# A change to a kernel

A Trainium2 kernel in Tile for eight cores. Each change is traced through the code before it is run; then its result is given, and at the end why.

## The inputs

From the reference program:

~~~python
D_MODEL = 2048
BATCH = 1
SEQ = 512
DEPTH = 1
HEAD_DIM = 64
FOX_HEADS = 8
SWA_HEADS = 8
SWA_KV_HEADS = 2
MOBA_HEADS = 8
FOX_WIDTH = FOX_HEADS * HEAD_DIM
SWA_WIDTH = SWA_HEADS * HEAD_DIM
SWA_KV_WIDTH = SWA_KV_HEADS * HEAD_DIM
MOBA_WIDTH = MOBA_HEADS * HEAD_DIM
Q_BLOCK = 128
SWA_WINDOW = 128
MOBA_BLOCK = 256
MOBA_TOPK = 3
MOBA_Q_CHUNK = 64
DEEPNORM_ALPHA = (2.0 * DEPTH) ** 0.25
DEEPNORM_BETA = (8.0 * DEPTH) ** -0.25
LN_EPS = 1e-5
FORGET_BIAS_INIT = 2.0
NEG_INF = -1e30
IN_SEGMENTS = (
    ("fox_q", FOX_WIDTH), ("fox_k", FOX_WIDTH), ("fox_v", FOX_WIDTH), ("fox_z", FOX_WIDTH), ("fox_f", FOX_HEADS),
    ("swa_q", SWA_WIDTH), ("swa_k", SWA_KV_WIDTH), ("swa_v", SWA_KV_WIDTH), ("swa_z", SWA_WIDTH),
    ("moba_q", MOBA_WIDTH), ("moba_k", MOBA_WIDTH), ("moba_v", MOBA_WIDTH), ("moba_z", MOBA_WIDTH),
    ("gate_fox", D_MODEL), ("gate_swa", D_MODEL), ("gate_moba", D_MODEL),
)
N_IN = sum(size for _, size in IN_SEGMENTS)
def setup_float32(seed: int = 0) -> dict:
    key = jax.random.key(0)
    ks = jax.random.split(key, 11)
    f32 = jnp.float32
    x = jax.random.normal(ks[0], (BATCH, SEQ, D_MODEL), f32)
    col_scale = jnp.concatenate([jnp.full((size,), DEEPNORM_BETA if name.endswith("_v") else 1.0, f32)
                                 for name, size in IN_SEGMENTS])
    forget_offset = jnp.concatenate([jnp.full((size,), FORGET_BIAS_INIT if name == "fox_f" else 0.0, f32)
                                     for name, size in IN_SEGMENTS])
    w_in = jax.random.normal(ks[1], (DEPTH, D_MODEL, N_IN), f32) * (D_MODEL ** -0.5) * col_scale
    b_in = 0.02 * jax.random.normal(ks[2], (DEPTH, N_IN), f32) + forget_offset
    swa_sinks = 0.5 * jax.random.normal(ks[3], (DEPTH, SWA_HEADS), f32)
    w_branch_fox = jax.random.normal(ks[4], (DEPTH, FOX_WIDTH, D_MODEL), f32) * (FOX_WIDTH ** -0.5) * DEEPNORM_BETA
    w_branch_swa = jax.random.normal(ks[5], (DEPTH, SWA_WIDTH, D_MODEL), f32) * (SWA_WIDTH ** -0.5) * DEEPNORM_BETA
    w_branch_moba = jax.random.normal(ks[6], (DEPTH, MOBA_WIDTH, D_MODEL), f32) * (MOBA_WIDTH ** -0.5) * DEEPNORM_BETA
    w_out = jax.random.normal(ks[7], (DEPTH, D_MODEL, D_MODEL), f32) * (D_MODEL ** -0.5) * DEEPNORM_BETA
    ln_gain = 1.0 + 0.02 * jax.random.normal(ks[8], (DEPTH, D_MODEL), f32)
    ln_bias = 0.02 * jax.random.normal(ks[9], (DEPTH, D_MODEL), f32)
    return {"x": x, "w_in": w_in, "b_in": b_in, "swa_sinks": swa_sinks,
            "w_branch_fox": w_branch_fox, "w_branch_swa": w_branch_swa, "w_branch_moba": w_branch_moba,
            "w_out": w_out, "ln_gain": ln_gain, "ln_bias": ln_bias}
def setup_float32(seed=0):
    import zlib
    import numpy as np
    out = dict(_drawn_inputs(seed))
    spreads = {}
    factors = {'b_in': 3.101,
     'swa_sinks': 8.0,
     'w_branch_swa': 3.345,
     'w_branch_moba': 2.983,
     'ln_gain': 8.207,
     'ln_bias': 7.974,
     'w_branch_fox': 5.018}
    for name, (base, spread) in spreads.items():
        noise = np.random.default_rng([zlib.crc32(name.encode()), seed]).standard_normal(out[name].shape)
        drawn = base * np.exp(spread * noise) if base else spread * noise
        out[name] = __import__('jax').numpy.asarray(drawn.astype(out[name].dtype))
    for name, factor in factors.items():
        out[name] = (out[name] * factor).astype(out[name].dtype)
    return out
def setup_inputs():
    return {k: jnp.asarray(v).astype(jnp.bfloat16) for k, v in setup_float32(0).items()}
~~~

## The kernel

This version passes the check below.

~~~python
import numpy as np
import concourse.bass as bass
from concourse import mybir
F32 = mybir.dt.float32
BF = mybir.dt.bfloat16
A = mybir.AluOpType
AF = mybir.ActivationFunctionType
D = 2048
S = 512
NK = 16
ALPHA = 2.0 ** 0.25
EPS = 1e-5
NEG = -1e30
GROUPS = [list(range(8))]
def input_shard_spec():
    return {}
def kernel(tc, ins, outs):
    nc = tc.nc
    x = ins["x"][0]
    w = ins["w_in"][0]
    b_in = ins["b_in"]
    out = outs[0][0]
    wkp = w.rearrange("(k p) n -> p k n", p=128)
    per_core = np.zeros((8, 8), np.float32)
    for c in range(8):
        per_core[c, 0] = 2.0 ** -(c + 1)
        per_core[c, 1] = NEG if c % 4 == 0 else 0.0
        per_core[c, 2:6] = [2.0 ** -(4 * (c // 4) + i + 1) for i in range(4)]
    per_core = nc.inline_tensor(per_core, name="per_core_tab")
    with tc.sbuf_pool(name="sb", bufs=1) as sb, tc.psum_pool(name="ps", bufs=1) as psp:
        BUFS = {"g": 2, "t": 3, "x": 2, "o": 1}
        def ps(tag, shape=(128, 512), dt=F32, name="bank"):
            return psp.tile(list(shape), dt, tag=tag, name=name, bufs=BUFS[tag])
        xs = [sb.tile([128, 4, 512], BF, name=f"xs{c}", tag=f"xs{c}") for c in range(4)]
        xT = sb.tile([128, NK, 128 + S], BF, name="xT")
        W = sb.tile([128, NK, 3, 2, 64], BF, name="W", tag="big16")
        Wvf = sb.tile([128, NK, 129], BF, name="Wvf")
        Wsq = [sb.tile([128, 4, 2, 256], BF, name=f"Wsq{c}", tag=f"wsq{c}") for c in range(4)]
        Wkv = sb.tile([128, NK, 128], BF, name="Wkv")
        Wg = sb.tile([128, NK, 3, 256], BF, name="Wg")
        Wb = sb.tile([128, 8, 256], BF, name="Wb")
        Wbs = sb.tile([128, 4, 256], BF, name="Wbs")
        Wo = sb.tile([128, 2, D], BF, name="Wo")
        still = sb.tile([128, 512], BF, name="still")
        nc.vector.memset(still[:], 0.0)
        idle = ps("o", name="idle")
        def warm(n):
            for _ in range(n):
                nc.tensor.matmul(idle[:], lhsT=still[:, 0:128], rhs=still[:], start=True, stop=True)
        warm(6)
        xv = x.rearrange("(t p) d -> p t d", p=128)
        def load_x(c, h, eng):
            cs = slice((c * 2 + h) * 256, (c * 2 + h + 1) * 256)
            eng.dma_start(out=xs[c][:, :, h * 256:h * 256 + 256], in_=xv[:, :, cs])
        load_x(0, 0, nc.sync)
        load_x(0, 1, nc.scalar)
        pid = nc.partition_id()
        grp = pid // 4
        blk_n = pid % 4
        ident = sb.tile([128, 128], BF, name="ident")
        nc.gpsimd.memset(ident[:], 0.0)
        nc.gpsimd.affine_select(out=ident[:], in_=ident[:], compare_op=A.not_equal, fill=1.0, base=0,
                                pattern=[[-1, 128]], channel_multiplier=1)
        wfox = w[:, 0:2048].rearrange("(k p) (g h d) -> p k g h d", p=128, g=4, h=8)
        wmob = w[:, 3336:5384].rearrange("(k p) (g h d) -> p k g h d", p=128, g=4, h=8)
        me = bass.ds(pid, 1)
        wgv = w[:, 5384:11528].rearrange("(k p) (g n) -> p k g n", p=128, g=3)
        cs = bass.ds(pid * 256, 256)
        def load_gate(g, n=2):
            for c in range(n):
                ks = slice(c * (NK // n), (c + 1) * (NK // n))
                nc.sync.dma_start(out=Wg[:, ks, g], in_=wgv[:, ks, g, cs])
        for c in range(4):
            ks = slice(c * 4, c * 4 + 4)
            if c:
                load_x(c, 0, nc.sync)
                load_x(c, 1, nc.scalar)
            nc.sync.dma_start(out=Wg[:, ks, 0], in_=wgv[:, ks, 0, cs])
            for i, g in enumerate((0, 1, 3)):
                nc.sync.dma_start(out=W[:, ks, i, 0, :], in_=wfox[:, ks, g, me, :])
                nc.scalar.dma_start(out=W[:, ks, i, 1, :], in_=wmob[:, ks, g, me, :])
        for c in range(2):
            ks = slice(c * 8, c * 8 + 8)
            nc.sync.dma_start(out=Wvf[:, ks, 0:64], in_=wfox[:, ks, 2, me, :])
            nc.scalar.dma_start(out=Wvf[:, ks, 64:128], in_=wmob[:, ks, 2, me, :])
        nc.sync.dma_start(out=Wvf[:, :, 128:129], in_=wkp[:, :, bass.ds(pid + 2048, 1)])
        g8 = sb.tile([8, 2, 256], BF, name="g8")
        for i, n in enumerate(("ln_gain", "ln_bias")):
            nc.gpsimd.dma_start(out=g8[:, i, :], in_=ins[n][0].rearrange("(c f) -> c f", c=8))
        spread = sb.tile([8, 128], BF, name="spread")
        nc.gpsimd.memset(spread[:], 0.0)
        sp3 = spread[:].rearrange("p (r c) -> p r c", c=8)
        nc.gpsimd.affine_select(out=sp3, in_=sp3, compare_op=A.not_equal, fill=1.0, base=0,
                                pattern=[[0, 16], [-1, 8]], channel_multiplier=1)
        bT = sb.tile([128, 3], BF, name="bT")
        bv = sb.tile([128, 129], BF, name="bv")
        bsq = sb.tile([128, 2, 2], BF, name="bsq")
        bkv = sb.tile([128, 2], BF, name="bkv")
        bg = sb.tile([128, 3, 2], BF, name="bg")
        pc = sb.tile([128, 8], F32, name="pc")
        sk = sb.tile([128, 4], BF, name="sk")
        bcol = lambda off, n: b_in[0, bass.ds(off, n)].unsqueeze(1)
        brow = lambda off, n: b_in[0, bass.ds(off, n)].partition_broadcast(128)
        for i, (o0, o1) in enumerate([(0, 3336), (512, 3848), (1536, 4872)]):
            nc.gpsimd.dma_start(out=bT[0:64, i:i + 1], in_=bcol(pid * 64 + o0, 64))
            nc.gpsimd.dma_start(out=bT[64:128, i:i + 1], in_=bcol(pid * 64 + o1, 64))
        nc.gpsimd.dma_start(out=bv[:, 0:64], in_=brow(pid * 64 + 1024, 64))
        nc.gpsimd.dma_start(out=bv[:, 64:128], in_=brow(pid * 64 + 4360, 64))
        nc.gpsimd.dma_start(out=bv[:, 128:129], in_=brow(pid + 2048, 1))
        nc.gpsimd.dma_start(out=pc[:], in_=per_core[me, :].squeeze(0).partition_broadcast(128))
        for i, o in enumerate((2056, 2824)):
            nc.gpsimd.dma_start(out=bsq[:, i, :], in_=b_in[0, bass.ds(grp * 256 + o, 256)].rearrange("(m p) -> p m", p=128))
        nc.gpsimd.dma_start(out=bkv[0:64, 0:1], in_=bcol(grp * 64 + 2568, 64))
        nc.gpsimd.dma_start(out=bkv[64:128, 0:1], in_=bcol(grp * 64 + 2568, 64))
        nc.gpsimd.dma_start(out=bkv[64:128, 1:2], in_=bcol(grp * 64 + 2696, 64))
        nc.gpsimd.dma_start(out=sk[:], in_=ins["swa_sinks"][0, bass.ds(grp * 4, 4)].partition_broadcast(128))
        for g in range(3):
            nc.gpsimd.dma_start(out=bg[:, g, :], in_=b_in[0, bass.ds(pid * 256 + 5384 + g * 2048, 256)].rearrange("(m p) -> p m", p=128))
        for c in range(2):
            ks = slice(c * 8, c * 8 + 8)
            for c2 in (2 * c, 2 * c + 1):
                for i, o in enumerate((2056, 2824)):
                    nc.sync.dma_start(out=Wsq[c2][:, :, i, :], in_=wkp[:, c2 * 4:c2 * 4 + 4, bass.ds(grp * 256 + o, 256)])
            for i, o in enumerate((2568, 2696)):
                nc.sync.dma_start(out=Wkv[:, ks, i * 64:i * 64 + 64], in_=wkp[:, ks, bass.ds(grp * 64 + o, 64)])
        load_gate(2)
        load_gate(1)
        hd = "(h d) c -> d h c"
        nc.sync.dma_start(out=Wb[0:64], in_=ins["w_branch_fox"][0].rearrange(hd, d=64)[:, :, cs])
        nc.sync.dma_start(out=Wb[64:128], in_=ins["w_branch_moba"][0].rearrange(hd, d=64)[:, :, cs])
        nc.sync.dma_start(out=Wbs[:], in_=ins["w_branch_swa"][0].rearrange("(t p) c -> p t c", p=128)[:, :, cs])
        nc.sync.dma_start(out=Wo[:], in_=ins["w_out"][0, cs, :].rearrange("(m p) e -> p m e", p=128))
        xr = sb.tile([128, 4, 256], BF, name="xr")
        nc.sync.dma_start(out=xr[:], in_=x.flatten().rearrange("(b s p f) -> s p b f", b=4, s=8, p=128)[me].squeeze(0))
        gb = [sb.tile([128, 256], F32, name=f"gb{i}") for i in range(2)]
        qf = sb.tile([128, 512], BF, name="qf")
        qm = sb.tile([128, 512], BF, name="qm")
        Vf = sb.tile([128, 4, 128], BF, name="Vf")
        Vm = sb.tile([128, 4, 128], BF, name="Vm")
        sq = sb.tile([128, 4, 128], BF, name="sq")
        Vs = sb.tile([128, 2, 2, 128], BF, name="Vs")
        svT = sb.tile([128, 256], BF, name="svT")
        nc.gpsimd.memset(xT[:, :, 0:128], 0.0)
        nc.gpsimd.memset(qf[64:128], 0.0)
        nc.gpsimd.memset(qm[0:64], 0.0)
        nc.gpsimd.memset(Vf[:, :, 64:128], 0.0)
        nc.gpsimd.memset(Vm[:, :, 0:64], 0.0)
        nc.gpsimd.memset(sq[:], 0.0)
        nc.gpsimd.memset(Vs[:], 0.0)
        nc.gpsimd.memset(svT[0:64], 0.0)
        causneg = sb.tile([128, 128], BF, name="causneg")
        nc.gpsimd.memset(causneg[:], 0.0)
        nc.gpsimd.affine_select(out=causneg[:], in_=causneg[:], compare_op=A.is_ge, fill=NEG, base=0,
                                pattern=[[-1, 128]], channel_multiplier=1)
        tri = sb.tile([128, 512], BF, name="tri")
        nc.gpsimd.memset(tri[:], 8.0)
        nc.gpsimd.affine_select(out=tri[:], in_=tri[:], compare_op=A.is_ge, fill=0.0, base=0,
                                pattern=[[1, 512]], channel_multiplier=-1)
        mb = sb.tile([128, 512], F32, name="mb", tag="mb")
        nc.gpsimd.iota(mb[:], pattern=[[8, 512]], base=-8 * 384, channel_multiplier=-8, allow_small_or_imprecise_dtypes=True)
        sd = sb.tile([128, 256], F32, name="sd")
        nc.gpsimd.iota(sd[:], pattern=[[8, 256]], base=-8 * 128, channel_multiplier=-8, allow_small_or_imprecise_dtypes=True)
        smask = sb.tile([128, 256], F32, name="smask")
        nc.gpsimd.memset(smask[:], 0.0)
        nc.gpsimd.affine_select(out=smask[:], in_=smask[:], compare_op=A.is_ge, fill=NEG, base=128,
                                pattern=[[-1, 256]], channel_multiplier=1)
        nc.gpsimd.affine_select(out=smask[:], in_=smask[:], compare_op=A.is_gt, fill=NEG, base=0,
                                pattern=[[1, 256]], channel_multiplier=-1)
        nc.vector.tensor_scalar(out=mb[:], in0=mb[:], scalar1=pc[:, 0:1], scalar2=None, op0=A.mult)
        nc.gpsimd.affine_select(out=mb[:], in_=mb[:], compare_op=A.is_ge, fill=NEG, base=384,
                                pattern=[[-1, 512]], channel_multiplier=1)
        blk = sb.tile([128, 128], F32, name="blk")
        nc.gpsimd.memset(blk[:], -1.0 / D)
        blk3 = blk[:].rearrange("p (r c) -> p r c", c=8)
        nc.gpsimd.affine_select(out=blk3, in_=blk3, compare_op=A.is_ge, fill=0.0, base=0,
                                pattern=[[-8, 16], [0, 8]], channel_multiplier=1)
        nc.gpsimd.affine_select(out=blk3, in_=blk3, compare_op=A.is_ge, fill=0.0, base=7,
                                pattern=[[8, 16], [0, 8]], channel_multiplier=-1)
        one = sb.tile([128, 1], F32, name="one")
        nc.gpsimd.memset(one[:], 1.0)
        eps = sb.tile([128, 2], F32, name="eps")
        nc.gpsimd.memset(eps[:], EPS)
        ida = sb.tile([128, 2, 128], BF, name="ida")
        nc.gpsimd.tensor_scalar(out=ida[:, 0], in0=ident[:], scalar1=ALPHA, scalar2=None, op0=A.mult)
        nc.vector.scalar_tensor_tensor(out=ida[:, 1], in0=ident[:], scalar=ALPHA, in1=ida[:, 0], op0=A.mult, op1=A.subtract)
        bTf = sb.tile([128, 3], F32, name="bTf")
        bh = sb.tile([128, 9], F32, name="bh")
        tg = sb.tile([128, 3, 2, 512], F32, name="tg")
        T = [ps("t", name=f"T{i}") for i in range(3)]
        def flip(k):
            xp = ps("x", [128, 4, 128], BF, name="xp")
            for t in range(4):
                nc.tensor.transpose(xp[:, t, :], xs[k // 4][:, t, k % 4 * 128:k % 4 * 128 + 128], ident[:])
            nc.vector.tensor_copy(xT[:, k, 128:640], xp[:].rearrange("p t f -> p (t f)"))
        def gate(g, m, k0=0, k1=NK, gp=None):
            gp = ps("g", name="gp") if gp is None else gp
            for k in range(k0, k1):
                nc.tensor.matmul(gp[:], lhsT=Wg[:, k, g, m * 128:(m + 1) * 128], rhs=xT[:, k, 128:640], start=k == 0, stop=k == NK - 1)
            if k1 == NK:
                i = 3 + g * 2 + m
                return nc.scalar.activation(tg[:, g, m], gp[:], AF.Tanh, bias=bh[:, i:i + 1], scale=0.5)
        g0 = [ps("g", name=f"g0{m}") for m in range(2)]
        def gates(k):
            if k < NK:
                for m in range(2):
                    gate(0, m, k, k + 1, g0[m])
        flip(0)
        flip(1)
        warm(1)
        gates(0)
        flip(2)
        gates(1)
        for k in range(NK):
            if k == 4:
                gbp = ps("o", [128, 2, 256], name="gbp")
                nc.tensor.matmul(gbp[:], lhsT=spread[:], rhs=g8[:], start=True, stop=True)
                for i in range(2):
                    nc.scalar.copy(gb[i][:], gbp[:, i])
            if k == 11:
                nc.vector.tensor_copy(bTf[:], bT[:])
                nc.vector.tensor_scalar(out=bh[:, 0:1], in0=bT[:, 2:3], scalar1=0.5, scalar2=None, op0=A.mult)
                nc.vector.tensor_scalar(out=bh[:, 1:3], in0=bsq[:, 1, :], scalar1=0.5, scalar2=None, op0=A.mult)
                nc.vector.tensor_scalar(out=bh[:, 3:9], in0=bg[:].rearrange("p a b -> p (a b)"), scalar1=0.5, scalar2=None, op0=A.mult)
            gates(k + 2)
            if k + 3 < NK:
                flip(k + 3)
            for i in range(3):
                nc.tensor.matmul(T[i][:], lhsT=W[:, k, i].rearrange("p a d -> p (a d)"), rhs=xT[:, k, 128:640], start=k == 0, stop=k == NK - 1)
        bsf = sb.tile([128, 6], F32, name="bsf")
        nc.vector.tensor_copy(bsf[:, 0:4], bsq[:].rearrange("p a b -> p (a b)"))
        nc.vector.tensor_copy(bsf[:, 4:5], bkv[:, 0:1])
        nc.vector.tensor_copy(bsf[64:128, 5:6], bkv[64:128, 1:2])
        skf = sb.tile([128, 2, 4], F32, name="skf")
        nc.vector.tensor_copy(skf[:, 0], sk[:])
        nc.vector.tensor_scalar(out=skf[:, 1], in0=sk[:], scalar1=8.0, scalar2=None, op0=A.mult)
        nc.vector.tensor_scalar(out=smask[:, 0:128], in0=smask[:, 0:128], scalar1=pc[:, 1:2], scalar2=None, op0=A.add)
        sbias = sb.tile([128, 4, 256], F32, name="sbias", tag="sbias")
        for i in range(4):
            nc.vector.scalar_tensor_tensor(out=sbias[:, i], in0=sd[:], scalar=pc[:, 2 + i:3 + i], in1=smask[:], op0=A.mult, op1=A.add)
        kT = sb.tile([128, 512], BF, name="kT")
        nc.vector.tensor_scalar(out=qm[64:128], in0=T[0][64:128], scalar1=bTf[64:128, 0:1], scalar2=None, op0=A.add)
        nc.scalar.activation(qf[0:64], T[0][0:64], AF.Identity, bias=bTf[0:64, 0:1])
        nc.vector.tensor_scalar(out=kT[:], in0=T[1][:], scalar1=bTf[:, 1:2], scalar2=None, op0=A.add)
        zt = sb.tile([128, 2, 512], F32, name="zt", tag="zt")
        nc.scalar.activation(zt[:, 0], T[2][:], AF.Tanh, bias=bh[:, 0:1], scale=0.5)
        nc.vector.tensor_scalar(out=zt[:, 1], in0=T[2][:], scalar1=bTf[:, 2:3], scalar2=None, op0=A.add)
        nc.vector.scalar_tensor_tensor(out=zt[:, 0], in0=zt[:, 0], scalar=1.0, in1=zt[:, 1], op0=A.add, op1=A.mult)
        fl = sb.tile([128, 6, 4], F32, name="fl")
        for t in range(4):
            vp = ps("g", [128, 129], name="vp")
            for k in range(NK):
                nc.tensor.matmul(vp[:], lhsT=xT[:, k, 128 + t * 128:256 + t * 128], rhs=Wvf[:, k], start=k == 0, stop=k == NK - 1)
            nc.vector.tensor_tensor(out=Vf[:, t, 0:64], in0=vp[:, 0:64], in1=bv[:, 0:64], op=A.add)
            nc.vector.tensor_tensor(out=Vm[:, t, 64:128], in0=vp[:, 64:128], in1=bv[:, 64:128], op=A.add)
            nc.vector.tensor_tensor(out=fl[:, 0, t:t + 1], in0=vp[:, 128:129], in1=bv[:, 128:129], op=A.add)
        mine = sb.tile([128, 768], BF, name="mine")
        every = sb.tile([128, 8, 768], BF, name="every")
        PTt = sb.tile([128, 2, 4, 512], BF, name="PTf", tag="ptf")
        PTf = {"f": PTt[:, 0], "m": PTt[:, 1]}
        PTs = sb.tile([128, 8, 128], BF, name="PTs")
        xsw = sb.tile([128, NK, 256], BF, name="xsw", tag="xsw")
        def softmax(at, sp, kn, bias, sink=None):
            L = at.tile([128, 512], F32, name="L")
            sm = at.tile([128, 4], F32, name="sm")
            nc.vector.tensor_tensor_reduce(out=L[:, 0:kn], in0=sp, in1=bias, scale=1.0, scalar=-3e38,
                                           op0=A.add, op1=A.max, accum_out=sm[:, 0:1])
            if sink is not None:
                nc.vector.tensor_scalar(out=sm[:, 1:2], in0=sm[:, 0:1], scalar1=sink[1], scalar2=-0.125, op0=A.max, op1=A.mult)
            else:
                nc.vector.tensor_scalar(out=sm[:, 1:2], in0=sm[:, 0:1], scalar1=-0.125, scalar2=None, op0=A.mult)
            P = at.tile([128, 512], BF, name="P")
            nc.scalar.activation(P[:, 0:kn], L[:, 0:kn], AF.Exp, bias=sm[:, 1:2], scale=0.125, accum_out=sm[:, 2:3])
            if sink is not None:
                nc.scalar.activation(sm[:, 3:4], sink[0], AF.Exp, bias=sm[:, 1:2])
                nc.vector.tensor_tensor(out=sm[:, 2:3], in0=sm[:, 2:3], in1=sm[:, 3:4], op=A.add)
            nc.vector.reciprocal(sm[:, 3:4], sm[:, 2:3])
            Pn = at.tile([128, 512], BF, name="Pn")
            nc.vector.tensor_scalar(out=Pn[:, 0:kn], in0=P[:, 0:kn], scalar1=sm[:, 3:4], scalar2=None, op0=A.mult)
            return Pn
        def logits(n, t):
            kn = (t + 1) * 128
            qs = slice(t * 128, kn)
            sp = ps("t", name="sp")
            if n == "f":
                nc.tensor.matmul(sp[:, 0:kn], lhsT=qf[:, qs], rhs=kT[:, 0:kn], start=True, stop=False)
                nc.tensor.matmul(sp[:, kn - 128:kn], lhsT=ident[:], rhs=causneg[:], start=False, stop=True)
            else:
                nc.tensor.matmul(sp[:, 0:kn], lhsT=qm[:, qs], rhs=kT[:, 0:kn], start=True, stop=True)
            return sp
        def attend(at, n, t, sp):
            kn = (t + 1) * 128
            bias = negc[:, 0:kn] if n == "f" else mb[:, 512 - kn:512]
            Pn = softmax(at, sp[:, 0:kn], kn, bias)
            pp = ps("x", [128, 4, 128], BF, name="pp")
            for j in range(t + 1):
                nc.tensor.transpose(pp[:, j], Pn[:, j * 128:kn if j == t else (j + 1) * 128], ident[:])
            nc.vector.tensor_copy(PTf[n][:, 0:t + 1, t * 128:kn], pp[:, 0:t + 1])
        early = [logits("m", t) for t in range(3)]
        negc = sb.tile([128, 512], F32, name="negc", tag="negc")
        with tc.sbuf_pool(name="att", bufs=3) as at:
            for c in range(4):
                nc.gpsimd.tensor_copy(xsw[:, c * 4:c * 4 + 4], xT[:, c * 4:c * 4 + 4, bass.ds(blk_n * 128, 256)])
            sqz = ps("g", [128, 4, 128], name="sqz")
            for i in range(4):
                for k in range(NK):
                    nc.tensor.matmul(sqz[:, i], lhsT=Wsq[k // 4][:, k % 4, i // 2, (i % 2) * 128:(i % 2) * 128 + 128], rhs=xsw[:, k, 128:256], start=k == 0, stop=k == NK - 1)
            skv = ps("g", [128, 256], name="skv")
            for k in range(NK):
                nc.tensor.matmul(skv[:], lhsT=Wkv[:, k], rhs=xsw[:, k], start=k == 0, stop=k == NK - 1)
            zsw = sb.tile([128, 2, 2, 128], F32, name="zsw")
            for j in range(2):
                nc.vector.tensor_scalar(out=sq[0:64, 2 * j], in0=sqz[0:64, j], scalar1=bsf[0:64, j:j + 1], scalar2=None, op0=A.add)
                nc.scalar.activation(sq[64:128, 2 * j + 1], sqz[64:128, j], AF.Identity, bias=bsf[64:128, j:j + 1])
                nc.scalar.activation(zsw[:, 0, j], sqz[:, 2 + j], AF.Tanh, bias=bh[:, 1 + j:2 + j], scale=0.5)
                nc.vector.tensor_scalar(out=zsw[:, 1, j], in0=sqz[:, 2 + j], scalar1=bsf[:, 2 + j:3 + j], scalar2=None, op0=A.add)
            nc.vector.scalar_tensor_tensor(out=zsw[:, 0], in0=zsw[:, 0], scalar=1.0, in1=zsw[:, 1], op0=A.add, op1=A.mult)
            skT = sb.tile([128, 256], BF, name="skT")
            for h in range(2):
                nc.vector.tensor_scalar(out=skT[h * 64:h * 64 + 64], in0=skv[0:64], scalar1=bsf[h * 64:h * 64 + 64, 4:5], scalar2=None, op0=A.add)
            nc.scalar.activation(svT[64:128], skv[64:128], AF.Identity, bias=bsf[64:128, 5:6])
            vsp = ps("x", [128, 2, 128], BF, name="vsp")
            for j in range(2):
                nc.tensor.transpose(vsp[:, j], svT[:, j * 128:(j + 1) * 128], ident[:])
            for a in range(2):
                nc.vector.tensor_copy(Vs[:, a, :, a * 64:a * 64 + 64], vsp[:, :, 64:128])
            nc.scalar.activation(fl[:, 1], fl[:, 0], AF.Abs)
            nc.scalar.activation(fl[:, 1], fl[:, 1], AF.Exp, scale=-1.0)
            nc.scalar.activation(fl[:, 1], fl[:, 1], AF.Ln, bias=1.0)
            nc.vector.scalar_tensor_tensor(out=fl[:, 2], in0=fl[:, 0], scalar=0.0, in1=fl[:, 1], op0=A.min, op1=A.subtract)
            fh = sb.tile([128, 2, 4], BF, name="fh")
            nc.vector.tensor_scalar(out=fh[:, 0], in0=fl[:, 2], scalar1=-1.0, scalar2=None, op0=A.mult)
            nc.vector.scalar_tensor_tensor(out=fh[:, 1], in0=fl[:, 2], scalar=-1.0, in1=fh[:, 0], op0=A.mult, op1=A.subtract)
            fb = sb.tile([128, 2, 4, 128], BF, name="fb")
            for i in range(2):
                nc.vector.tensor_copy(fb[:, i], fh[:, i].unsqueeze(2).to_broadcast([128, 4, 128]))
            ncp = ps("o", name="ncp")
            for t in range(4):
                for i in range(2):
                    nc.tensor.matmul(ncp[:, t * 128:512], lhsT=fb[:, i, t], rhs=tri[:, 0:512 - t * 128], start=t == 0 and i == 0, stop=t == 3 and i == 1)
            nc.scalar.copy(negc[:], ncp[:])
            for t in range(4):
                attend(at, "m", t, early[t] if t < 3 else logits("m", t))
            for t in range(4):
                attend(at, "f", t, logits("f", t))
            ofm = ps("o", name="ofm")
            for t in range(4):
                qs = slice(t * 128, (t + 1) * 128)
                for n, Vn in (("m", Vm), ("f", Vf)):
                    for j in range(t + 1):
                        nc.tensor.matmul(ofm[:, qs], lhsT=Vn[:, j], rhs=PTf[n][:, j, qs], start=n == "m" and j == 0, stop=n == "f" and j == t)
            nc.vector.tensor_tensor(out=mine[:, 0:512], in0=ofm[:], in1=zt[:, 0], op=A.mult)
            ppn = []
            for i in range(4):
                sp = ps("t", [128, 256], name="ssp")
                nc.tensor.matmul(sp[:], lhsT=sq[:, i], rhs=skT[:], start=True, stop=True)
                ppn.append(softmax(at, sp[:], 256, sbias[:, i], (skf[:, 0, i:i + 1], skf[:, 1, i:i + 1])))
                pp = ps("x", [128, 2, 128], BF, name="spp")
                for j in range(2):
                    nc.tensor.transpose(pp[:, j], ppn[i][:, j * 128:(j + 1) * 128], ident[:])
                nc.vector.tensor_copy(PTs[:, 2 * i:2 * i + 2], pp[:])
            osw = ps("o", [128, 2, 128], name="osw")
            for i in range(4):
                a = i % 2
                for j in range(2):
                    nc.tensor.matmul(osw[:, i // 2], lhsT=Vs[:, a, j], rhs=PTs[:, 2 * i + j], start=a == 0 and j == 0, stop=a == 1 and j == 1)
            nc.vector.tensor_tensor(out=mine[:, 512:768].rearrange("p (a b) -> p a b", a=2), in0=osw[:], in1=zsw[:, 0], op=A.mult)
        recv = [sb.tile([128, 8, 256], BF, name=f"recv{b}", tag=f"wsq{b}") for b in range(4)]
        ov = out.flatten().rearrange("(b s p f) -> b p s f", b=4, s=8, p=128)
        final = [sb.tile([128, 8, 256], BF, name=f"final{b}", tag=f"xs{b}") for b in range(4)]
        gate(2, 0)
        gate(2, 1)
        def after(late, early):
            tc.add_manual_dep(late.ins, early.ins.name, mybir.DependencyInfo(mybir.DependencyClass.NoSync, mybir.DependencyReason.DATA), reason="order")
        with tc.collective(replica_groups=GROUPS, shared_outs=[t[:] for t in [every] + recv + final], sems=10) as cc:
            inc = cc.remote_dma_broadcast_einops(every[:], mine[:], remote_sem=cc.sems[0], repeat="R p f -> S p R f")
            cc.wait_inc(cc.sems[0], inc, acquire=[every[:]])
            gate(1, 0)
            last_tanh = gate(1, 1)
            after(nc.scalar.activation(eps[:, 1:2], eps[:, 0:1], AF.Sqrt), last_tanh)
            yT = sb.tile([128, 2, 512], BF, name="yT")
            u = [sb.tile([128, 3, 512], F32, name=f"u{m}", tag=("ptf", "xsw")[m]) for m in range(2)]
            stt = lambda o, t_, p_: nc.vector.scalar_tensor_tensor(out=o, in0=t_, scalar=1.0, in1=p_, op0=A.add, op1=A.mult)
            B = []
            for m in range(2):
                ms = slice(m * 128, (m + 1) * 128)
                bf, bm = ps("t" if m == 0 else "x", name="bf"), ps("t" if m == 0 else "x", name="bm")
                bs = ps("t" if m == 0 else "o", [128, 4, 128], name="bs")
                B.append((bf, bm))
                for h in range(4):
                    gq, j = h // 2, h % 2
                    nc.tensor.matmul(bs[:], lhsT=Wbs[:, h, ms], rhs=every[:, gq * 4:gq * 4 + 4, 512 + j * 128:640 + j * 128], start=h == 0, stop=h == 3)
                for h in range(8):
                    st = dict(start=h == 0, stop=h == 7)
                    nc.tensor.matmul(bf[:], lhsT=Wb[0:64, h, ms], rhs=every[0:64, h, 0:512], **st)
                    nc.tensor.matmul(bm[:], lhsT=Wb[64:128, h, ms], rhs=every[64:128, h, 0:512], **st)
                stt(u[m][:, 2], tg[:, 1, m], bs[:].rearrange("p a b -> p (a b)"))
            def combine(m, q):
                stt(u[m][:, 0, q], tg[:, 0, m, q], B[m][0][:, q])
                stt(u[m][:, 1, q], tg[:, 2, m, q], B[m][1][:, q])
                nc.vector.tensor_tensor(out=u[m][:, 0, q], in0=u[m][:, 0, q], in1=u[m][:, 2, q], op=A.add)
                nc.vector.tensor_tensor(out=yT[:, m, q], in0=u[m][:, 0, q], in1=u[m][:, 1, q], op=A.add)
            combine(0, slice(0, 512))
            rows = [slice(b * 128, (b + 1) * 128) for b in range(4)]
            combine(1, rows[0])
            combine(1, rows[1])
            partt = sb.tile([128, 4, D], BF, name="part", tag="big16")
            last = {}
            def chain(engine, ins):
                if engine in last:
                    after(ins, last[engine])
                last[engine] = ins
            def project(b):
                part = partt[:, b]
                ops = [ps("gtgt"[e], name="op") for e in range(4)]
                for m, e in ([(m, e) for m in range(2) for e in range(4)] if b == 0 else [(m, e) for e in range(4) for m in range(2)]):
                        op = ops[e]
                        mm = nc.tensor.matmul(op[:], lhsT=yT[:, m, b * 128:(b + 1) * 128], rhs=Wo[:, m, e * 512:(e + 1) * 512], start=m == 0, stop=m == 1)
                        if b >= 2:
                            chain("pe", mm)
                for e, op in enumerate(ops):
                    if b == 3 and e == 3:
                        c = e * 512
                        nc.scalar.activation(part[:, c:c + 256], op[:, 0:256], AF.Copy, scale=0.25)
                        nc.vector.tensor_scalar(out=part[:, c + 256:c + 512], in0=op[:, 256:512], scalar1=0.25, scalar2=None, op0=A.mult)
                        continue
                    dst = part[:, e * 512:(e + 1) * 512]
                    if e % 2 or (b < 2 and e == 0):
                        nc.scalar.activation(dst, op[:], AF.Copy, scale=0.25)
                    else:
                        nc.vector.tensor_scalar(out=dst, in0=op[:], scalar1=0.25, scalar2=None, op0=A.mult)
                inc = cc.remote_dma_broadcast_einops(
                    recv[b][:].rearrange_multi_partition("(p c) r f -> p c r f", c=8), part.rearrange("p (c f) -> p c f", c=8),
                    remote_sem=cc.sems[1 + b], rearrange="R (S p) c f -> S p c R f", strict_dest=False)
                cc.wait_inc(cc.sems[1 + b], inc, acquire=[recv[b][:]])
            parts_of = [[slice(0, 128)]] * 3 + [[slice(0, 64), slice(64, 128)]]
            hps, hss, mvs = [], [], []
            def reduce_rows(b):
                hp = ps("xxtx"[b], name="hp")
                hs = sb.tile([128, 2, 256], F32, name=f"hs{b}", tag=("zt", "sbias", "negc", "mb")[b])
                mv = sb.tile([128, 8], F32, name=f"mv{b}")
                for i in range(2):
                    chain("pe", nc.tensor.matmul(hp[:, 0:256], lhsT=ida[:, i], rhs=xr[:, b], start=i == 0, stop=False))
                for r in range(8):
                    chain("pe", nc.tensor.matmul(hp[:, 0:256], lhsT=ident[:], rhs=recv[b][:, r], start=False, stop=r == 7))
                hps.append(hp[:, 0:256])
                hss.append(hs)
                mvs.append((mv, hp[:, 256:257], hp[:, 257:258], hp[:, 256:258]))
            def row_sums(b):
                mv, h = mvs[b][0], hps[b]
                chain("act", nc.scalar.activation(hss[b][:, 1], h, AF.Identity, accum_out=mv[:, 0:1]))
                chain("act", nc.scalar.activation(hss[b][:, 0], h, AF.Square, accum_out=mv[:, 1:2]))
            def row_means(b):
                chain("pe", nc.tensor.matmul(mvs[b][3], lhsT=blk[:], rhs=mvs[b][0][:, 0:2], start=True, stop=True))
            def variance(b):
                mv, nmean, nsq, _ = mvs[b]
                chain("dve", nc.vector.tensor_scalar(out=mv[:, 4:5], in0=nmean, scalar1=nmean, scalar2=nsq, op0=A.mult, op1=A.add))
                chain("dve", nc.vector.tensor_scalar(out=mv[:, 5:6], in0=mv[:, 4:5], scalar1=0.0, scalar2=None, op0=A.min))
                chain("act", nc.scalar.activation(mv[:, 7:8], mv[:, 5:6], AF.Sqrt, bias=eps[:, 0:1], scale=-1.0))
            def centre(b):
                chain("dve", nc.vector.scalar_tensor_tensor(out=hss[b][:, 1], in0=hss[b][:, 1], scalar=mvs[b][1], in1=gb[0][:], op0=A.add, op1=A.mult))
            def rstd(b):
                chain("dve", nc.vector.reciprocal(mvs[b][0][:, 6:7], mvs[b][0][:, 7:8]))
            def scale(b):
                for ps_ in parts_of[b]:
                    chain("dve", nc.vector.scalar_tensor_tensor(out=final[b][ps_, 0], in0=hss[b][ps_, 1], scalar=mvs[b][0][ps_, 6:7], in1=gb[1][ps_], op0=A.mult, op1=A.add))
            project(0)
            combine(1, rows[2])
            project(1)
            combine(1, rows[3])
            project(2)
            reduce_rows(0)
            row_sums(0)
            project(3)
            for step, b in [(row_means, 0), (variance, 0), (reduce_rows, 1), (centre, 0), (rstd, 0), (scale, 0), (row_sums, 1),
                            (reduce_rows, 2), (row_means, 1), (row_sums, 2), (variance, 1), (reduce_rows, 3), (centre, 1), (rstd, 1),
                            (scale, 1), (row_means, 2), (row_sums, 3), (variance, 2), (centre, 2), (rstd, 2), (scale, 2),
                            (row_means, 3), (variance, 3), (centre, 3), (rstd, 3), (scale, 3)]:
                step(b)
            pieces = [(b, ps_) for b in range(4) for ps_ in parts_of[b]]
            for arm in tc.SwitchCoreId([mybir.EngineType.Pool], n=512):
                for n, (b, ps_) in enumerate(pieces if arm.logical % 8 else []):
                    cc.remote_dma_broadcast_einops(final[b][ps_], final[b][ps_, 0], remote_sem=cc.sems[5 + n], repeat="R p f -> S p R f")
            for n, (b, ps_) in enumerate(pieces):
                cc.wait_inc(cc.sems[5 + n], 7 * 2, acquire=[final[b][ps_]])
            with tc.If(pid == 0):
                for b, ps_ in pieces:
                    nc.sync.dma_start(out=ov[b][ps_], in_=final[b][ps_])
~~~

## The check

Each version is built for the chip and then run in the instruction-level simulator with its race detector on. The run must end, and the outputs must be finite and agree with the reference within bounds. A version can fail by a data race, a semaphore race, a deadlock, NaN or inf, wrong values, a read of memory that it has not written, or a refusal by the build. The simulator fills memory that was never written with NaN and refuses most reads of bytes that still belong to an earlier tile. Tile gives a tile its slot at its first write; tiles of one tag take their slots in the order in which the code first writes them, while other ready work may be reordered; a deadlock over slots is found when the kernel is built. The race detector takes semaphore waits and drains, with what follows from them, as order. Queue order serves between TensorE's matmuls and transposes, except in the row-tile case below; on another engine it does not order a compute instruction's write after an earlier compute instruction's read, whatever the distance. It also counts as data races, when nothing orders them, two engines on one PSUM bank and 32-partition quadrant, reads included; two matmuls from different row tiles of one tiling mode into one bank and quadrant; and two Pool instructions in which different Q7 cores both read or both write the same 16 partitions, the cores being counted from each operand's start partition. A wait on an engine's compute instruction covers its earlier compute instructions. Most reads of SBUF or PSUM bytes last written under another tensor's name are refused, padding included.

## Change 1, to the kernel above

~~~diff
--- before.py
+++ after.py
@@ -187,11 +187,14 @@
         bh = sb.tile([128, 9], F32, name="bh")
         tg = sb.tile([128, 3, 2, 512], F32, name="tg")
         T = [ps("t", name=f"T{i}") for i in range(3)]
+        def after(late, early):
+            tc.add_manual_dep(late.ins, early.ins.name, mybir.DependencyInfo(mybir.DependencyClass.NoSync, mybir.DependencyReason.DATA), reason="order")
+        flips = []
         def flip(k):
             xp = ps("x", [128, 4, 128], BF, name="xp")
             for t in range(4):
                 nc.tensor.transpose(xp[:, t, :], xs[k // 4][:, t, k % 4 * 128:k % 4 * 128 + 128], ident[:])
-            nc.vector.tensor_copy(xT[:, k, 128:640], xp[:].rearrange("p t f -> p (t f)"))
+            flips.append(nc.vector.tensor_copy(xT[:, k, 128:640], xp[:].rearrange("p t f -> p (t f)")))
         def gate(g, m, k0=0, k1=NK, gp=None):
             gp = ps("g", name="gp") if gp is None else gp
             for k in range(k0, k1):
@@ -211,32 +214,32 @@
         flip(2)
         gates(1)
         for k in range(NK):
-            if k == 4:
-                gbp = ps("o", [128, 2, 256], name="gbp")
-                nc.tensor.matmul(gbp[:], lhsT=spread[:], rhs=g8[:], start=True, stop=True)
-                for i in range(2):
-                    nc.scalar.copy(gb[i][:], gbp[:, i])
-            if k == 11:
-                nc.vector.tensor_copy(bTf[:], bT[:])
-                nc.vector.tensor_scalar(out=bh[:, 0:1], in0=bT[:, 2:3], scalar1=0.5, scalar2=None, op0=A.mult)
-                nc.vector.tensor_scalar(out=bh[:, 1:3], in0=bsq[:, 1, :], scalar1=0.5, scalar2=None, op0=A.mult)
-                nc.vector.tensor_scalar(out=bh[:, 3:9], in0=bg[:].rearrange("p a b -> p (a b)"), scalar1=0.5, scalar2=None, op0=A.mult)
+            if k == NK - 3:
+                after(nc.vector.tensor_copy(bTf[:], bT[:]), flips[-1])
+                after(nc.vector.tensor_scalar(out=bh[:, 0:1], in0=bT[:, 2:3], scalar1=0.5, scalar2=None, op0=A.mult), flips[-1])
+                after(nc.vector.tensor_scalar(out=bh[:, 1:3], in0=bsq[:, 1, :], scalar1=0.5, scalar2=None, op0=A.mult), flips[-1])
+                after(nc.vector.tensor_scalar(out=bh[:, 3:9], in0=bg[:].rearrange("p a b -> p (a b)"), scalar1=0.5, scalar2=None, op0=A.mult), flips[-1])
             gates(k + 2)
             if k + 3 < NK:
                 flip(k + 3)
             for i in range(3):
-                nc.tensor.matmul(T[i][:], lhsT=W[:, k, i].rearrange("p a d -> p (a d)"), rhs=xT[:, k, 128:640], start=k == 0, stop=k == NK - 1)
+                tm = nc.tensor.matmul(T[i][:], lhsT=W[:, k, i].rearrange("p a d -> p (a d)"), rhs=xT[:, k, 128:640], start=k == 0, stop=k == NK - 1)
+            if k == 9:
+                gbp = ps("o", [128, 2, 256], name="gbp")
+                after(nc.tensor.matmul(gbp[:], lhsT=spread[:], rhs=g8[:], start=True, stop=True), tm)
+                for i in range(2):
+                    nc.scalar.copy(gb[i][:], gbp[:, i])
         bsf = sb.tile([128, 6], F32, name="bsf")
-        nc.vector.tensor_copy(bsf[:, 0:4], bsq[:].rearrange("p a b -> p (a b)"))
-        nc.vector.tensor_copy(bsf[:, 4:5], bkv[:, 0:1])
-        nc.vector.tensor_copy(bsf[64:128, 5:6], bkv[64:128, 1:2])
+        after(nc.vector.tensor_copy(bsf[:, 0:4], bsq[:].rearrange("p a b -> p (a b)")), flips[-1])
+        after(nc.vector.tensor_copy(bsf[:, 4:5], bkv[:, 0:1]), flips[-1])
+        after(nc.vector.tensor_copy(bsf[64:128, 5:6], bkv[64:128, 1:2]), flips[-1])
         skf = sb.tile([128, 2, 4], F32, name="skf")
-        nc.vector.tensor_copy(skf[:, 0], sk[:])
-        nc.vector.tensor_scalar(out=skf[:, 1], in0=sk[:], scalar1=8.0, scalar2=None, op0=A.mult)
-        nc.vector.tensor_scalar(out=smask[:, 0:128], in0=smask[:, 0:128], scalar1=pc[:, 1:2], scalar2=None, op0=A.add)
+        after(nc.vector.tensor_copy(skf[:, 0], sk[:]), flips[-1])
+        after(nc.vector.tensor_scalar(out=skf[:, 1], in0=sk[:], scalar1=8.0, scalar2=None, op0=A.mult), flips[-1])
+        after(nc.vector.tensor_scalar(out=smask[:, 0:128], in0=smask[:, 0:128], scalar1=pc[:, 1:2], scalar2=None, op0=A.add), flips[-1])
         sbias = sb.tile([128, 4, 256], F32, name="sbias", tag="sbias")
         for i in range(4):
-            nc.vector.scalar_tensor_tensor(out=sbias[:, i], in0=sd[:], scalar=pc[:, 2 + i:3 + i], in1=smask[:], op0=A.mult, op1=A.add)
+            after(nc.vector.scalar_tensor_tensor(out=sbias[:, i], in0=sd[:], scalar=pc[:, 2 + i:3 + i], in1=smask[:], op0=A.mult, op1=A.add), flips[-1])
         kT = sb.tile([128, 512], BF, name="kT")
         nc.vector.tensor_scalar(out=qm[64:128], in0=T[0][64:128], scalar1=bTf[64:128, 0:1], scalar2=None, op0=A.add)
         nc.scalar.activation(qf[0:64], T[0][0:64], AF.Identity, bias=bTf[0:64, 0:1])
@@ -369,8 +372,6 @@
         final = [sb.tile([128, 8, 256], BF, name=f"final{b}", tag=f"xs{b}") for b in range(4)]
         gate(2, 0)
         gate(2, 1)
-        def after(late, early):
-            tc.add_manual_dep(late.ins, early.ins.name, mybir.DependencyInfo(mybir.DependencyClass.NoSync, mybir.DependencyReason.DATA), reason="order")
         with tc.collective(replica_groups=GROUPS, shared_outs=[t[:] for t in [every] + recv + final], sems=10) as cc:
             inc = cc.remote_dma_broadcast_einops(every[:], mine[:], remote_sem=cc.sems[0], repeat="R p f -> S p R f")
             cc.wait_inc(cc.sems[0], inc, acquire=[every[:]])
~~~

### Trace

1. The diff in its order.
 - `after` moves up to just behind `T`. It touches no memory.
 - `flips = []` is new, and `flip(k)` now appends its `tensor_copy`. It touches `xT[:, k, 128:640]` and the `x` PSUM tag as before.
 - The `k == 4` block (`gbp`, tag `o`, `gb[0]`, `gb[1]`) leaves its place.
 - The `k == 11` block (`bTf`, `bh[:, 0:9]`) moves to `k == NK - 3`, with four edges to `flips[-1]`.
 - The T matmul's result is bound to `tm`. Behind it, `k == 9` holds the `gbp` matmul with an edge to `tm`, and the two copies.
 - The writes of `bsf`, `skf`, `smask` and `sbias` each get an edge to `flips[-1]`.
 - The later definition of `after` goes.

2. Names. `after` is now defined in `kernel`'s body before the loop. Its later callers (`after(nc.scalar.activation(eps[:, 1:2], ...), last_tanh)` and `chain`) sit in the same function, below it, so they still resolve. The list `early = [logits("m", t) ...]` shares a name with a parameter of `after`, but the parameter is local to that function. `flips` and `tm` are assigned nowhere else. Names close.

3. What is `flips[-1]` at `k == 13`? Before the loop come `flip(0)`, `flip(1)`, `flip(2)`. In the loop, k=0 calls `flip(3)`, k=6 calls `flip(9)`, and k=12 calls `flip(15)`, because 12+3=15 < 16. At k=13 the test 16 < 16 is false. So at the top of trip 13 the list has 16 entries and `flips[-1]` is the copy of xT chunk 15. It stays that for all later edges, since no `flip` follows. Every edge therefore points from a later instruction to one already traced.

4. Is `bh` still written before its first read? The first reader is the tanh in `gate` when `k1 == NK`: `bias=bh[:, i:i + 1]`, with i = 3 and 4 for g=0. `gates(k + 2)` gives `gate(0, m, 15, 16, g0[m])` when k + 2 = 15, that is at k=13. In that trip the `if k == NK - 3` block comes above `gates(k + 2)`. So `bh[:, 3:9]` is written in code before the tanh reads columns 3 and 4, and Tile records a true read-after-write from DVE to ScalarE. One trip later would have read unwritten bytes; here the order holds by a few lines.

5. Other readers of the moved block: `bTf[64:128, 0:1]` for `qm`, `bTf[0:64, 0:1]` for `qf`, `bTf[:, 1:2]` for `kT`, and `bh[:, 0:1]` and `bTf[:, 2:3]` for `zt` all come after the loop. `bh[:, 1 + j:2 + j]` is read in the `att` pool and `bh` 5 to 8 by `gate(2, ...)` and `gate(1, ...)` later still. The sources `bT`, `bsq` and `bg` are filled by GpSimd DMAs traced long before. Nothing reads earlier than a write.

6. Could the edges close a cycle? The copy for chunk 15 needs four transposes into `xp`, which need `xs[3]`, `ident`, and an `x` slot. Tag `x` has two slots. `xp` of flip 15 takes the slot of flip 13, freed by flip 13's DVE copy. None of this needs `bTf`, `bh`, `bsf`, `skf`, `smask` or `sbias`. The tanh of gate 0 waits on `bh`, hence behind flip 15, and frees the two `g` slots for `vp`; flip 15 uses no `g` slot. The T banks are read by ops using `bTf`, and `early` logits need those `t` slots afterwards, again behind flip 15 in code. No path returns from flip 15 to its dependents.

7. The `gbp` move. Tag `o` has one slot, and its tiles in first-write order are `idle`, `gbp`, `ncp`, `ofm`, `osw`, `bs` (m=1). The last write of `idle` is `warm(1)` before the loop, so moving `gbp` from trip 4 to trip 9 leaves that sequence unchanged. `ncp` is first written in the `att` block, after the copies in code. The edge makes `gbp` follow `tm`, the i=2 matmul of trip 9. `tm` needs `W`, `xT[:, 9]` and `T[2]`, none of which waits on tag `o`. The `o` sequence does not lock.

8. Is there a bank conflict around `gbp`? Its neighbours on TensorE write `T[0..2]` (tag `t`), `xp` (tag `x`) and `g0` (tag `g`). The tags take 2+3+2+1 = 8 slots of one bank each: `gbp` is [128, 2, 256] fp32, 2048 bytes per partition, exactly one. ScalarE's `nc.scalar.copy(gb[i][:], gbp[:, i])` reads a bank no matmul in trips 10 to 15 writes. `ncp` reuses it only after both copies, through the slot release. The row-tile question: `spread` has 8 partitions while `still` in `warm` has 128, so these two run in different tile shapes, not two row tiles of one mode, and hundreds of matmuls sit between them. The race rule for row tiles names one tiling mode. That suspicion closes on `lhsT=still[:, 0:128]`.

9. Does `gb` arrive in time? `gb[0]` is first read in `centre`, `gb[1]` in `scale`, both inside the collective. Both halves [128, 256] are written by the two copies. Values are unchanged: `gbp` still gets one matmul with `start=True, stop=True` over the whole tile.

10. Does a NoSync edge drop a needed semaphore? That would matter if late and early shared bytes. The flip 15 copy reads `xp` and writes `xT[:, 15, 128:640]`; the late ops touch `bTf`, `bh`, `bsf`, `skf`, `smask`, `sbias` and their sources. `tm` writes `T[2]` while `gbp` is in tag `o`. No pair shares memory, so the edge carries only issue order on one engine (DVE to DVE, PE to PE), and the true dependencies stay tracked separately.

11. Dependent ops inside the edged group: `sbias[:, i]` reads `smask` right after the `smask[:, 0:128]` add. The Trainium skill's VectorE page warns that the DRAIN between ops does not make a same-engine read-after-write safe. Here both lines are ordinary Tile-traced accesses to one tile, and Tile supplies the semaphore; the edge to `flips[-1]` replaces nothing. `qm` reading `bTf` as a scalar is the same case.

12. Operand legality: every moved or wrapped instruction keeps its operands. `bsf[64:128, 5:6]` from `bkv[64:128, 1:2]` starts both in quadrant 2. The DVE ops with two SBUF tensor inputs, `sd` and `smask` in `sbias`, both start at partition 0. No allocation is added.

13. Forecast. The riskiest access is the tanh's read of `bh` in trip 13, and it is closed by the `if k == NK - 3` block standing above `gates(k + 2)`. The edges point backward to same-engine instructions and form no cycle; the `o` order is kept; the arithmetic is identical. No fault was found, so the version should pass.

Verdict before the run: it passes the check (chance of passing: 95 in 100).

### Result

The version passed the check.

## Why change 1 passed

A near version read memory that it had not written, or went out of bounds:

~~~text
concourse.bass_interp.WorkerFailure: Worker process crashed during simulation: 1 (exit code 1), 2 (exit code 1), 3 (exit code 1), 4 (exit code 1), 5 (exit code 1), 6 (exit code 1), 7 (exit code 1), 8 (exit code 1)
Worker 1 raised RuntimeError: Attempt to read data for sbuf tensor bh_287 (id: 53) accessed memory that's uninitialized
(The other workers' errors are in this exception's `raised`, and on stderr.)
~~~

From that version to this one:

~~~diff
--- before.py
+++ after.py
@@ -215,4 +215,9 @@
         gates(1)
         for k in range(NK):
+            if k == NK - 3:
+                after(nc.vector.tensor_copy(bTf[:], bT[:]), flips[-1])
+                after(nc.vector.tensor_scalar(out=bh[:, 0:1], in0=bT[:, 2:3], scalar1=0.5, scalar2=None, op0=A.mult), flips[-1])
+                after(nc.vector.tensor_scalar(out=bh[:, 1:3], in0=bsq[:, 1, :], scalar1=0.5, scalar2=None, op0=A.mult), flips[-1])
+                after(nc.vector.tensor_scalar(out=bh[:, 3:9], in0=bg[:].rearrange("p a b -> p (a b)"), scalar1=0.5, scalar2=None, op0=A.mult), flips[-1])
             gates(k + 2)
             if k + 3 < NK:
@@ -225,8 +230,4 @@
                 for i in range(2):
                     nc.scalar.copy(gb[i][:], gbp[:, i])
-        after(nc.vector.tensor_copy(bTf[:], bT[:]), flips[-1])
-        after(nc.vector.tensor_scalar(out=bh[:, 0:1], in0=bT[:, 2:3], scalar1=0.5, scalar2=None, op0=A.mult), flips[-1])
-        after(nc.vector.tensor_scalar(out=bh[:, 1:3], in0=bsq[:, 1, :], scalar1=0.5, scalar2=None, op0=A.mult), flips[-1])
-        after(nc.vector.tensor_scalar(out=bh[:, 3:9], in0=bg[:].rearrange("p a b -> p (a b)"), scalar1=0.5, scalar2=None, op0=A.mult), flips[-1])
         bsf = sb.tile([128, 6], F32, name="bsf")
         after(nc.vector.tensor_copy(bsf[:, 0:4], bsq[:].rearrange("p a b -> p (a b)")), flips[-1])
~~~

The place where the change could most easily have broken is the bias of gate 0's tanh. `gates(k + 2)` reaches `gate(0, m, 15, 16, g0[m])` when k = 13. There `k1 == NK` holds, so `AF.Tanh` with `bias=bh[:, i:i + 1]` is traced inside the loop, for columns 3 and 4. What keeps it right is `if k == NK - 3:` standing above `gates(k + 2)` in the same trip: `bh[:, 3:9]` is written in code before the read, and Tile orders ScalarE behind VectorE.

The near version issues the same four VectorE lines after the loop. The tanh is then traced with no earlier writer of `bh`, and a later write gives it nothing to wait for. The message, a read of `bh_287` that is "uninitialized", names that tensor. It does not name the instruction, but the code leaves only this tanh (for m = 0 and m = 1): no other reader of `bh` is traced before those writes.

The deciding rule comes from the code and the message: a Tile dependency runs from an earlier traced write to a later read. The added edges do not disturb this. `flip(15)` is called at k = 12, so `flips[-1]` at k = 13 is the last flip, which waits on none of the edged instructions. The kernel before the change wrote `bh` at `k == 11`, also before the tanh.

The trace in hindsight. The forecast was right. Step 4 decided it: it found the tanh in trip 13 and the block above it, and its remark that one trip later would read unwritten bytes matches the near version's failure. Step 3 fixes `flips[-1]` correctly. Step 8 is false in "hundreds of matmuls sit between them": from `warm(1)` to `gbp` there are 2 + 4 + 2 TensorE instructions before the loop and 10 × 9 in trips 0 to 9, 98 in all, 44 of them transposes. The pass settles, for this build, that the edges make no cycle and that the `o` slot order holds. It settles nothing about `spread` and `still` on the chip (not run).

To carry over. When a block that fills a bias tile is moved across an unrolled loop, find the trip whose look-ahead call (here `gates(k + 2)`) first reads that tile, and check that the write is still traced above it.
